# A change to a kernel

A Trainium2 kernel in raw Bass. Each change is traced through the code before it is run; then its result is given, and at the end why.

## The inputs

From the reference program:

~~~python
D_MODEL = 1024
BATCH = 1
SEQ = 512
DEPTH = 2
PLE_DIM = 256
MLA_HEADS = 8
MLA_NOPE = 64
MLA_ROPE = 32
MLA_V = 64
MLA_QK = MLA_NOPE + MLA_ROPE
MLA_Q_LORA = 384
MLA_KV_LORA = 128
ROPE_THETA = 10000.0
Q_BLOCK = 128
FNET_GROUPS = 4
GQA_Q_HEADS = 8
GQA_KV_HEADS = 2
GQA_GROUP = GQA_Q_HEADS // GQA_KV_HEADS
GQA_HEAD_DIM = 64
WINDOW = 128
WIN_BLOCK = 128
FFN_DIM = -(-8 * D_MODEL // (3 * 256)) * 256
RMS_EPS = 1e-6
IN_SPLITS = (MLA_Q_LORA, MLA_KV_LORA, MLA_ROPE,
             GQA_Q_HEADS * GQA_HEAD_DIM, GQA_KV_HEADS * GQA_HEAD_DIM, GQA_KV_HEADS * GQA_HEAD_DIM,
             D_MODEL, D_MODEL, D_MODEL)
IN_COLS = sum(IN_SPLITS)
HEAD_DIM = 64
A_HEADS = 8
B_HEADS = 4
DILATED_CONFIGS = ((128, 1), (512, 4), (2048, 16))
MAX_WINDOW = 2048
A_WIDTH = A_HEADS * HEAD_DIM
B_QK_WIDTH = B_HEADS * 2 * HEAD_DIM
B_V_WIDTH = B_HEADS * 2 * HEAD_DIM
ATTN_IN = 3 * A_WIDTH + 2 * B_QK_WIDTH + B_V_WIDTH
ATTN_OUT = A_WIDTH + B_V_WIDTH
LRU_WIDTH = D_MODEL
def setup_inputs(seed=0):
    out = dict(first_inputs(seed))
    for name, value in second_inputs(seed + 1).items():
        if name != "x":
            out[name + "_2"] = value
    return out
def setup_inputs(seed=0):
    import zlib
    import numpy as np
    out = dict(_drawn_inputs(seed))
    spreads = {}
    factors = {'mla_q_norm': 4.023,
     'gqa_sink': 5.316,
     'attn_norm_2': 6.695,
     'a_q_norm_2': 8.0,
     'a_k_norm_2': 8.0,
     'b_q_norm_2': 8.0,
     'b_k_norm_2': 8.0,
     'b_sub_norm_2': 8.0,
     'b_lam_q1_2': 7.848,
     'b_lam_k1_2': 8.0,
     'rec_norm_2': 8.0,
     'rec_conv_b_2': 5.307,
     'rec_gate_a_b_2': 58.297,
     'rec_gate_x_b_2': 56.971,
     'ffn_norm_2': 5.825,
     'ffn_conv_b_2': 8.0}
    for name, (base, spread) in spreads.items():
        noise = np.random.default_rng([zlib.crc32(name.encode()), seed]).standard_normal(out[name].shape)
        drawn = base * np.exp(spread * noise) if base else spread * noise
        out[name] = __import__('jax').numpy.asarray(drawn.astype(out[name].dtype))
    for name, factor in factors.items():
        out[name] = (out[name] * factor).astype(out[name].dtype)
    return out
~~~

## The kernel

This version passes the check below. Parts that the changes do not touch are left out, as marked.

~~~python
from contextlib import ExitStack
import numpy as np
import concourse.bass as bass
from concourse import mybir
P = 128
SEQ = 512
ST = SEQ // P
DM = 1024
DT = DM // P
LAYERS = 2
FFN1 = 2816
FT1 = FFN1 // P
FFN2 = 3 * DM
FT2 = FFN2 // P
MLA_H, MLA_QK, MLA_NOPE, MLA_ROPE, MLA_V = 8, 96, 64, 32, 64
Q_LORA, KV_LORA = 384, 128
QT = Q_LORA // P
HD = 64
# ... lines 19 to 27 left out
FGROUP = 256
FGROUPS = DM // FGROUP
UH = SEQ // 2 + 2
# ... lines 31 to 52 left out
    at, n = {}, 0
# ... lines 54 to 63 left out
    for name, tiles in names:
        at[name] = n
# ... lines 66 to 123 left out
class Stage:
# ... lines 125 to 127 left out
        self.kind, self.reps, self.units, self.tiles, self.per = kind, reps, units, tiles, per
        self.u0, self.t0, self.base = u0, t0, base
# ... lines 130 to 132 left out
        self.first, self.last, self.op, self.mode, self.heads, self.comps = first, last, op, mode, heads, comps
        self.out, self.l, self.proj, self.rope, self.qk, self.att = out, l, proj, rope, qk, att
        self.norm, self.taps = norm, taps
    def at(self, signal, k, r=0):
        return self.base.get(signal, 0) + r * self.per.get(signal, 0) + k
    def unit(self, j, r=0):
        return self.u0 + r * self.units + j
    def bank(self, k):
        return (self.t0 + k) % BANKS
    def use(self, k, r=0):
        return (self.t0 + k) // BANKS + r * (self.tiles // BANKS)
def plan():
    steps, count = [], {}
    at = [0, 0]
    def add(kind, reps=1, units=0, tiles=0, per=(), **opt):
        st = Stage(kind, reps, units, tiles, dict(per), u0=at[0], t0=at[1], base=dict(count), **opt)
        at[0] += reps * units
        at[1] += reps * tiles
        for k, v in st.per.items():
            count[k] = count.get(k, 0) + reps * v
        steps.append(st)
        return st
    def norm(rb, width, where="now"):
        return add("norm", per={k: 1 for k in ("norm_summed", "mean_square_ready", "factors_ready", "factors_spread", "factor_rows_ready")}, rb=rb, width=width, where=where)
    def operand(src, dst, gain, n, stat, y=None, gy=None, t=0, made=None):
        per = {"operand_hi_ready": n, "operand_ready": n}
# ... lines 159 to 162 left out
        return add("operand", per=per, src=src, dst=dst, gain=gain, n=n, stat=stat, y=y, gy=gy, t=t, made=made)
    def need(kt):
        return count["operand_ready"] - kt
    def branch(kt, src, first, last, op=None, norms=()):
        op, per = need(kt) if op is None else op, {"gate_ready": 2} | ({} if first else {"product_ready": 2})
        if last:
            per |= {"operand_hi_ready": 2, "operand_ready": 2}
        return add("branch", 4, 4, 4, per, kt=kt, src=src, first=first, last=last, op=op, norm=norms)
# ... lines 171 to 176 left out
        per = {}
# ... lines 178 to 181 left out
    def attention(mode, heads, comps, out, **opt):
        n = heads * comps * ST
        per = {k: n for k in ("scores_ready", "neg_max_ready", "exp_ready", "inverse_ready", "probs_ready", "probs_turned", "turned_copied")}
        per |= {"item_multiplied": n}
        per |= {"gqa": {"sink_exp_ready": n, "sink_added": n}, "mla": {"max_ready": n}, "dilated": {"bias_scaled": heads}, "diff": {"lambda_applied": n}}[mode]
# ... lines 187 to 190 left out
        return add("attention", tiles=heads, per=per, mode=mode, heads=heads, comps=comps, out=out, **opt)
    add("init", tiles=DT, per={"rows_turned": DT, "dft_hi_ready": 1, "dft_lo_ready": 1})
    for l in range(LAYERS):
        operand("X", "H", f"norm_mix_pre{l}", DT, True, **(dict(made=steps[0]) if l == 0 else {}), **(dict(y="YP", gy=f"norm_ple{l - 1}") if l else {}))
        op = need(DT)
        n = norm("X", DM, "inner")
        f = add("fourier", tiles=2 * ST + 2 * FGROUPS + 1, per={"channels_transformed": 8, "tokens_transformed": 9, "operand_hi_ready": 8, "dft_loaded": 32, "nyquist_cleared": 2, "nyquist_loaded": 16}, op=op, norm=n, l=l)
        if l == 0:
            add("tables1", per={"table_stepped": 16, "table_looked_up": 8})
        add("fourier_branch", units=2 * DT, tiles=3 * DT, per={"weights_folded": 2 * DT, "gate_ready": DT, "unfolded": DT, "product_ready": DT}, made=f)
        pr = add("proj", units=11, tiles=12, per={"keys_cleared": 1, "keys_copied": 4, "values_turned": 1})
        attention("gqa", GQA_H, 1, "OC", l=l, proj=pr)
        need_oc = need(GQA_H // 2)
        operand("CQ", "CQ", f"mla_q_norm{l}", QT, True, made=pr)
        nq = norm("Q", Q_LORA, "inner")
        operand("CQ", "CQ", f"mla_kv_norm{l}", 1, True, t=QT, made=pr)
        nk = norm("K", KV_LORA, "inner")
        need_cq = need(QT + 1)
        branch(GQA_H // 2, "OC", False, False, need_oc, (nq, nk))
        heads = add("mla_heads", units=5, tiles=20, per={"part_multiplied": 4 + 11}, op=need_cq)
        rp = add("rope", tiles=MLA_H + 1, per={"rope_rotated": 9, "cos_applied": 9, "rope_added": 9, "rope_keys_spread": 1}, proj=pr, heads=heads)
        attention("mla", MLA_H, 1, "OA", l=l, rope=rp)
        branch(MLA_H // 2, "OA", False, True)
        out_y("MG", DT, "YH")
        norm("Y", DM)
        operand("X", "H", f"norm_ffn_pre{l}", DT, True, y="YH", gy=f"norm_mix_post{l}")
        op = need(DT)
        n = norm("X", DM, "inner")
        add("swiglu", FT1 // 2, 4, 4, {"gate_ready": 2, "product_ready": 2, "operand_hi_ready": 2, "operand_ready": 2}, op=op, norm=n)
        out_y("F1", FT1, "YH")
        norm("Y", DM)
        add("ple_in", tiles=2, per={"ple_loaded": 16, "ple_turned": 2, "operand_hi_ready": 2, "operand_ready": 2}, l=l)
        operand("X", "H", None, DT, False, y="YH", gy=f"norm_ffn_post{l}")
        add("zero", per={"sum_cleared": 1})
        add("ple", 4, 4, 4, {"product_ready": 2, "square_ready": 2, "square_added": 2}, op=need(DT + 2))
        norm("Y", DM)
    operand("X", "H", "attn_norm_20", DT, True, y="YP", gy=f"norm_ple{LAYERS - 1}")
    op = need(DT)
    n = norm("X", DM, "inner")
# ... lines 230 to 236 stand in the diff
    residual("O2", DT, "ffn_norm_20")
    def conv_ffn(l, gain):
        op = need(DT)
        n = norm("X", DM, "inner")
        add("zero_u", per={"zeros_set": 1}, taps=3)
        add("conv_ffn", FT2 // 2, 4, 4, {"conv_begun": 4, "conv_tap_added": 8, "gate_ready": 2, "product_ready": 2, "operand_hi_ready": 2, "operand_ready": 2}, l=l, op=op, norm=n)
        residual("F2", FT2, gain)
    conv_ffn(0, "rec_norm_20")
    op = need(DT)
    n = norm("X", DM, "inner")
    add("zero_u", per={"zeros_set": 1}, taps=4)
    add("rec_conv", 2, 4, 4, {"conv_begun": 4, "conv_tap_added": 12, "operand_hi_ready": 4, "operand_ready": 4}, op=op, norm=n)
    add("rec_lru", units=2 + DT, tiles=3 * DT, per={"part_multiplied": 14, "gate_ready": DT, "decay_abs_ready": 1, "decay_exp_ready": 1, "decay_stepped": LP_STEPS, "decay_ready": 8, "tanh_ready": 8, "decay_squared": 8, "decay_rest_ready": 8,
# ... lines 250 to 252 left out
    add("out", tiles=8, per={"rows_turned": 8, "output_stored": 16 * ST})
    return steps
STEPS = plan()
def build(nc, wall, wnyq, xin, pin, posi, posc, cols, consts, gmask, dft, dftc, dil, lamv, out_):
    with ExitStack() as ctx:
# ... lines 258 to 268 left out
        X = place("X", [P, DT, SEQ])
# ... lines 270 to 272 left out
        HQ = place("HQ", [P, 16, SEQ], at=h_at)
# ... lines 274 to 285 left out
        RC = {k: place(f"RC{k}", [P, 16]) for k in "XYQK"}
        MX, NM, SM, RS, ES = (place(n, [P, 4]) for n in ("MX", "NM", "SM", "RS", "ES"))
# ... lines 288 to 302 left out
        def work(name, shape, at, dt=F32):
            return place(name, shape, dt, at=s_at + int(at * KB))
        XROWS = work("XROWS", [P, ST, DM], 0)
        POSI, POSC_I = work("POSI", [P, SEQ], 64, I32), work("POSC_I", [P, ST], 66, I32)
        POSF, POSC = work("POSF", [P, SEQ], 68), work("POSC", [P, ST], 70)
        ANG, TURN = work("ANG", [P, SEQ], 72), work("TURN", [P, SEQ], 74)
        GM, TDRAW = work("GM", [P, 3 * P], 76), work("TDRAW", [P, 2, FGROUP], 32)
        DFT, PG = work("DFT", [P, 2, ST, UH], 0), work("PG", [P, ST, FGROUPS, FGROUP], 9)
        OBH, OBL = work("OBH", [P, DT, UH], 25, F32R), work("OBL", [P, DT, UH], 33.5, F32R)
        WF, WN, NY = work("WF", [P, FOLDED, 2 * FGROUPS * P], 42), work("WN", [P, DM], 50), work("NY", [P, UH], 54)
        MG = work("MG", [P, DT, SEQ], 80)
        CQ, QC, K2 = work("CQ", [P, 4, SEQ], 0), work("QC", [P, 4, SEQ], 30), work("K2", [P, 4, SEQ], 38)
        VCT, VR, KRAW = work("VCT", [P, SEQ], 58), work("VR", [P, ST, P], 60), work("KRAW", [P, SEQ], 12)
        RBQ, RBK = work("RBQ", [P, SEQ], 8), work("RBK", [P, SEQ], 10)
        PT, BT = work("PT", [P, TURNED, SEQ], 14), work("BT", [P, 2, ST, 3 * P], 46)
        CQH, CQL = work("CQH", [P, 4, SEQ], 14, F32R), work("CQL", [P, 4, SEQ], 22, F32R)
        QA, KA, VA = work("QA", [P, MLA_H, SEQ], 30), work("KA", [P, MLA_H, SEQ], 46), work("VA", [P, ST, SEQ], 0)
        OCH, OCL = work("OCH", [P, 4, SEQ], 62, F32R), work("OCL", [P, 4, SEQ], 70, F32R)
        OAH, OAL = work("OAH", [P, 4, SEQ], 62, F32R), work("OAL", [P, 4, SEQ], 70, F32R)
        MGH, MGL = work("MGH", [P, DT, SEQ], 14, F32R), work("MGL", [P, DT, SEQ], 30, F32R)
        F1H, F1L = work("F1H", [P, FT1, SEQ], 0, F32R), work("F1L", [P, FT1, SEQ], 44, F32R)
        POH, POL, PROWS = work("POH", [P, 2, SEQ], 0, F32R), work("POL", [P, 2, SEQ], 4, F32R), work("PROWS", [P, ST, PLE], 8)
        YP = work("YP", [P, DT, SEQ], 16)
        QKV, PT2 = work("QKV", [P, ST, 3 * DM], 0), work("PT2", [P, TURNED, SEQ], 48)
# ... lines 327 to 332 stand in the diff
        RT, IT = work("RT", [P, DT, SEQ], 64), work("IT", [P, DT, SEQ], 80)
        DECAY = work("DECAY", [P, DT, SEQ], 32)
        ROH, ROL = work("ROH", [P, DT, SEQ], 16, F32R), work("ROL", [P, DT, SEQ], 48, F32R)
        YROWS = work("YROWS", [P, ST, DM], 0)
        pair = {"H": (HH, HL), "OB": (OBH, OBL), "OC": (OCH, OCL), "OA": (OAH, OAL), "MG": (MGH, MGL), "CQ": (CQH, CQL),
                "F1": (F1H, F1L), "O2": (O2H, O2L), "F2": (F2H, F2L), "RO": (ROH, ROL)}
        source = {"X": X, "CQ": CQ, "YH": YH, "YP": YP}
        RB = {"X": RBX, "Y": RBY, "Q": RBQ, "K": RBK}
        ps = [ctx.enter_context(nc.psum_tensor(f"ps{b}", [P, SEQ], F32)) for b in range(8)]
        score_ps, turn_ps, stat_ps = ps[4:6], ps[6:8], ps[7]
        raw = [sem(f"raw{s}") for s in range(SLOTS)]
        wt_hi, wt_lo = sem("wt_hi"), sem("wt_lo")
        unit_used = sem("unit_used")
        bank_free = [sem(f"bank_free{b}") for b in range(BANKS)]
# ... lines 347 to 350 left out
        S = {}
# ... lines 352 to 355 left out
        for st in STEPS:
            for name in st.per:
                sig(name)
        def repeat(e, st, body, peel=0):
# ... lines 360 to 378 left out
        def half(h, n=HD):
            return slice((h % 2) * n, (h % 2) * n + n)
# ... lines 381 to 385 left out
        def _(sp):
# ... lines 387 to 390 left out
            with sp.Fori(0, left) as i:
                for s in range(SLOTS):
                    sp.wait_ge(unit_used, i * SLOTS + s + 1)
                    sp.dma_start(WRAW[:, s, :], wall[bass.ds((i + 1) * SLOTS + s, 1)].rearrange("o p n -> (o p) n"))\
                      .then_inc(raw[s], 16)
            for u in range(SLOTS + left * SLOTS, NU):
                sp.wait_ge(unit_used, u - SLOTS + 1)
                sp.dma_start(WRAW[:, u % SLOTS, :], wall[u]).then_inc(raw[u % SLOTS], 16)
        @block.tensor
        def _(pe):
# ... lines 401 to 406 left out
            def tile(st, j, k, r, src, kt, k0=0, ready=None, start=True, stop=True):
# ... lines 408 to 417 left out
                mm.then_inc(unit_used, 1)
            def norm(st):
# ... lines 420 to 429 left out
            def init(st):
# ... lines 431 to 439 left out
            def fourier(st):
# ... lines 441 to 475 left out
            def fourier_branch(st):
                f = st.made
                for n in range(DT):
# ... lines 479 to 496 left out
                    mm.then_inc(unit_used, 1)
            def branch(st):
                def body(r):
                    for j in range(4):
# ... lines 501 to 504 left out
                        if isinstance(r, int) and r == 0 and j < len(st.norm):
                            norm(st.norm[j])
# ... lines 507 to 515 left out
            def mla_heads(st):
                hi, lo = pair["CQ"]
                k = 0
                for j in range(4):
                    weights(st.unit(j))
                    s = st.unit(j) % SLOTS
                    for c in range(2):
# ... lines 523 to 529 left out
                        mm.then_inc(S["part_multiplied"] if c == 0 else unit_used, 1)
# ... lines 531 to 539 left out
                for t in range(ST):
# ... lines 541 to 547 left out
                    pe.matmul(o, hi[:, QT, at], wlo, start=False, stop=True).then_inc(S["part_multiplied"] if t < ST - 1 else unit_used, 1)
                    k += 1
            def rope(st):
# ... lines 551 to 561 left out
            def attention(st):
                mode = st.mode
                items = attention_items(st)
                pt = PT if mode in ("gqa", "mla") else PT2
                def operands(h, c, t):
                    a, b = spans(mode, t)
                    at, ks = slice(t * P, (t + 1) * P), slice(a * P, b * P)
                    if mode == "gqa":
                        kv = h // (GQA_H // 2)
                        return QC[:, h // 2, at], K2[:, 2 * kv + h % 2, ks]
# ... lines 572 to 579 stand in the diff
                    if mode == "mla":
                        return VA[:, kt, h // 2 * P:(h // 2 + 1) * P]
                    if mode == "dilated":
                        return QKV[:, kt, 4 * SEQ + h // 2 * P:4 * SEQ + (h // 2 + 1) * P]
                    return QKV[:, kt, 5 * SEQ + h * P:5 * SEQ + (h + 1) * P]
                pe.wait_ge(S["factor_rows_ready"], st.at("factor_rows_ready", 0))
                if mode == "gqa":
# ... lines 587 to 592 stand in the diff
                for i in range(len(items) + DEPTH + 1):
                    if i < len(items):
                        h, c, t = items[i]
                        free = "exp_ready" if mode == "mla" else "scores_read"
                        if i >= 2:
                            pe.wait_ge(S[free], st.at(free, i - 1))
                        else:
                            if st.at("exp_ready", 0) > 0:
                                pe.wait_ge(S["exp_ready"], st.at("exp_ready", 0))
                        if mode == "dilated":
                            pe.wait_ge(bank_free[st.qk.bank(h // 2)], st.qk.use(h // 2) + 1)
                            pe.wait_ge(bank_free[st.qk.bank(4 + h // 2)], st.qk.use(4 + h // 2) + 1)
                        if mode == "diff":
                            pe.wait_ge(bank_free[st.qk.bank(8 + h)], st.qk.use(8 + h) + 1)
                            pe.wait_ge(bank_free[st.qk.bank(12 + h)], st.qk.use(12 + h) + 1)
# ... lines 608 to 641 left out
            def loop_h(st):
                def body(r):
                    first = isinstance(r, int) and r == 0
                    for j in range(4):
                        tile(st, j, j, r, pair["H"], DT, ready=st.op if first and j == 0 and st.norm is not None else None)
                        if first and j == 0 and st.norm is not None:
                            norm(st.norm)
                repeat(pe, st, body, 1)
            def qkv(st):
                def body(r):
                    first = isinstance(r, int) and r == 0 and st.norm is not None
                    for m in range(st.units // 2):
# ... lines 654 to 670 left out
                        mm.then_inc(unit_used, 2)
                        if first and m == 0:
                            norm(st.norm)
                repeat(pe, st, body, 1)
            def qk_norm(st):
                for f in range(16):
                    pe.wait_ge(bank_free[st.bank(f)], st.use(f))
                    pe.wait_ge(S["qk_normed"], st.at("qk_normed", (f // 4) * 4 + 4))
                    c0 = f * P
                    for s in range(ST):
                        mm = pe.transpose(ps[st.bank(f)][:, s * P:(s + 1) * P], QKV[:, s, c0:c0 + P], IDENT[:, :])
                    mm.then_inc(S["qk_turned"], 1)
            def sub_norm(st):
# ... lines 684 to 714 left out
            def rec_lru(st):
                k = 0
                for j in range(2):
                    weights(st.unit(j))
                    s = st.unit(j) % SLOTS
                    for n in range(DT):
# ... lines 721 to 723 left out
                        three(ps[st.bank(k)][:, :], (slice(None), s, slice(n * P, (n + 1) * P)), XRH[:, n, :], XRL[:, n, :],
                              True, True).then_inc(S["part_multiplied"] if n < DT - 1 else unit_used, 1)
# ... lines 726 to 738 left out
            does = dict(init=init, fourier=fourier, fourier_branch=fourier_branch, branch=branch, proj=proj, mla_heads=mla_heads, rope=rope,
                        attention=attention, out_y=out_y, residual=out_y, swiglu=loop_h, conv_ffn=loop_h, rec_conv=loop_h, qkv=qkv, qk_norm=qk_norm, sub_norm=sub_norm, ple_in=ple_in, ple=ple,
# ... lines 741 to 747 left out
        def _(act):
            def split_of(st, j, r=0):
# ... lines 750 to 753 left out
                if isinstance(r, int) and n + r * st.units in FOLDS:
                    f = FOLDS[n + r * st.units]
                    act.wait_ge(S["weights_folded"], 2 * f + 2)
                    act.activation(WHI[:, s, :], WF[:, f % FOLDED, :], ACT.Copy).then_inc(wt_hi, 1)
# ... lines 758 to 760 left out
                act.activation(WHI[:, s, :], WRAW[:, s, :], ACT.Copy).then_inc(wt_hi, 1)
# ... lines 762 to 766 left out
            def init(st):
# ... lines 768 to 773 left out
                act.activation(TDH[:, :, :], TDRAW[:, :, :], ACT.Copy).then_inc(S["dft_hi_ready"], 1)
# ... lines 775 to 785 left out
            def operand(st):
# ... lines 787 to 793 left out
                for i in range(st.n):
# ... lines 795 to 797 left out
                    scale = dict(scale=col(st.gain, i)) if st.gain else {}
                    act.activation(hi[:, t, :], src[:, t, :], ACT.Copy, **scale).then_inc(S["operand_hi_ready"], 1)
                    if st.stat:
                        square(st, src[:, t, :], i)
            def norm(st):
                act.wait_ge(S["factors_spread"], st.at("factors_spread", 1))
                act.activation(RB[st.rb][:, :], stat_ps[:, :], ACT.Copy).then_inc(S["factor_rows_ready"], 1)
            def fourier(st):
# ... lines 806 to 809 left out
                if st.u0 == 0:
                    for u in range(AHEAD):
                        if u in FOLDS:
                            act.wait_ge(S["weights_folded"], 2 * FOLDS[u] + 2)
                            act.activation(WHI[:, u, :], WF[:, FOLDS[u] % FOLDED, :], ACT.Copy).then_inc(wt_hi, 1)
                        else:
                            act.wait_ge(raw[u], 16)
                            act.activation(WHI[:, u, :], WRAW[:, u, :], ACT.Copy).then_inc(wt_hi, 1)
                for k in range(2 * ST):
                    pair_, s = k // ST, k % ST
                    act.wait_ge(S["channels_transformed"], st.at("channels_transformed", k + 1))
                    act.activation(PG[:, s, 2 * pair_:2 * pair_ + 2, :], ps[st.bank(k)][:, :].rearrange("p (g n) -> p g n", g=2),
                                   ACT.Copy, scale=RC["X"][:, s:s + 1]).then_inc(bank_free[st.bank(k)], 1)
                for i in range(2 * FGROUPS):
                    k = COLS_EVEN + i
                    act.wait_ge(S["tokens_transformed"], st.at("tokens_transformed", i + 1))
                    act.activation(OBH[:, i, :], ps[st.bank(k)][:, 0:UH], ACT.Copy).then_inc(S["operand_hi_ready"], 1)
                k = NYQUIST
                act.wait_ge(S["tokens_transformed"], st.at("tokens_transformed", 9))
                act.activation(NY[0:FGROUPS, :], ps[st.bank(k)][0:FGROUPS, 0:UH], ACT.Copy).then_inc(bank_free[st.bank(k)], 1)
            def fourier_branch(st):
                for n in range(DT):
# ... lines 832 to 836 left out
                    act.wait_ge(unit_used, st.unit(2 * n + 1) + 1)
                    if n >= 2:
                        act.wait_ge(bank_free[st.bank(k - 7)], st.use(k - 7) + 1)
                    act.activation(TM[:, n % 2, 0:UH], ps[st.bank(k)][:, 0:UH], ACT.Copy).then_inc(bank_free[st.bank(k)], 1)
# ... lines 841 to 852 left out
            def proj(st):
                for j in range(11):
                    act.wait_ge(unit_used, st.unit(j))
# ... lines 856 to 859 left out
            def mla_heads(st):
                for j in range(4):
                    act.wait_ge(unit_used, st.unit(j))
                    split_of(st, j)
                act.wait_ge(unit_used, st.unit(4))
                split_of(st, 4)
                for t in range(ST):
# ... lines 867 to 869 left out
                    else:
                        act.wait_ge(unit_used, st.unit(4) + 1)
                    act.activation(VA[:, t, :], ps[st.bank(k)][:, :], ACT.Copy, scale=RC["K"][:, t:t + 1])\
                       .then_inc(bank_free[st.bank(k)], 1)
            def rope(st):
                act.wait_ge(S["rope_added"], st.at("rope_added", 1))
                src = KRAW[MLA_NOPE:MLA_QK, :].rearrange("p (o s) -> p o s", o=1).to_broadcast([MLA_ROPE, MLA_H, SEQ])
                act.activation(KA[MLA_NOPE:MLA_QK, :, :], src, ACT.Copy).then_inc(S["rope_keys_spread"], 1)
            def attention(st):
# ... lines 879 to 882 left out
                for i in range(len(items) + DEPTH):
                    if i < len(items):
# ... lines 885 to 889 left out
                        if mode == "mla":
                            if i >= 4:
                                act.wait_ge(S["probs_turned"], st.at("probs_turned", i - 3))
                            act.activation(SG[:, s, 0:w], score_ps[i % 2][:, 0:w], ACT.Exp, bias=NM[:, s:s + 1],
                                           scale=MLA_QK ** -0.5, accum_out=SM[:, s:s + 1]).then_inc(S["exp_ready"], 1)
# ... lines 895 to 908 left out
                    if mode != "diff":
                        for p in range(st.heads // 2):
                            if i == min((2 * p + 2) * ST + DEPTH + 3, len(items) + DEPTH - 1):
                                act.wait_ge(bank_free[st.bank(2 * p)], st.use(2 * p) + 1)
                                act.wait_ge(bank_free[st.bank(2 * p + 1)], st.use(2 * p + 1) + 1)
                                act.activation(hi[:, p, :], TM[:, p % 2, :], ACT.Copy).then_inc(S["operand_hi_ready"], 1)
            def out_y(st):
                n = st.units // 4
                def body(r):
                    for j in range(st.units):
                        k = j // n
                        act.wait_ge(unit_used, st.unit(j if j % n == n - 1 else j - 1, r) + 1)
                        if j % n == n - 1:
                            act.wait_ge(S["square_added"], st.at("square_added", k - 1, r))
                            act.activation(tile_of(r * 4 + k, source[st.y]), ps[st.bank(k)][:, :], ACT.Copy)
# ... lines 924 to 926 left out
            def residual(st):
                n = st.units // 4
                def body(r):
                    for j in range(st.units):
                        k = j // n
                        if j % n == n - 1 and st.gain:
# ... lines 933 to 935 left out
                            act.activation(tile_of(t, HH), tile_of(t, X), ACT.Copy, scale=col(st.gain, t)).then_inc(S["operand_hi_ready"], 1)
                            act.activation(SQ[:, k % 2, :], tile_of(t, X), ACT.Square).then_inc(S["square_ready"], 1)
                        else:
                            act.wait_ge(unit_used, st.unit(j, r))
                        split_of(st, j, r)
                repeat(act, st, body, 0 if st.u0 + st.reps * st.units + AHEAD < NU else st.reps)
            def swiglu(st):
                def body(r):
                    for j in range(4):
# ... lines 945 to 947 left out
                        else:
                            act.wait_ge(S["product_ready"], st.at("product_ready", 1 + j // 2, r))
                            act.activation(tile_of(r * 2 + j // 2, F1H), TM[:, j // 2, :], ACT.Copy).then_inc(S["operand_hi_ready"], 1)
                        split_of(st, j, r)
                repeat(act, st, body)
            def ple_in(st):
                act.dma_start(PROWS[:, :, :], pin[st.l].rearrange("o (s p) d -> p (o s) d", p=P)).then_inc(S["ple_loaded"], 16)
                for t in range(2):
                    act.wait_ge(S["ple_turned"], st.at("ple_turned", t + 1))
                    act.activation(TM[:, t, :], ps[st.bank(t)][:, :], ACT.Copy).then_inc(bank_free[st.bank(t)], 1)
                    act.wait_ge(bank_free[st.bank(t)], st.use(t) + 1)
                    act.activation(POH[:, t, :], TM[:, t, :], ACT.Copy).then_inc(S["operand_hi_ready"], 1)
            def ple(st):
                def body(r):
                    for j in range(4):
                        k = j // 2
                        act.wait_ge(unit_used, st.unit(j, r) + 1)
                        if j % 2 == 0:
                            act.wait_ge(S["product_ready"], st.at("product_ready", k - 1, r))
                        act.activation(SG[:, j, :], ps[st.bank(j)][:, :], ACT.Sigmoid if j % 2 else ACT.Copy)\
# ... lines 968 to 978 left out
            def qkv(st):
                def body(r):
                    for m in range(st.units // 2):
                        split_of(st, 2 * m, r)
                        for s in range(ST):
# ... lines 984 to 986 left out
                            if s == 2:
                                act.wait_ge(unit_used, st.unit(2 * m + 1, r) + 1)
                            c = (st.n + r * 2 + m) * 2 * P
                            dst = QKV[:, s, c:c + 2 * P] if isinstance(c, int) else QKV[:, s, bass.ds(c, 2 * P)]
                            a = act.activation(dst, ps[st.bank(k)][:, (s % 2) * 2 * P:(s % 2 + 1) * 2 * P], ACT.Copy,
                                               scale=RC["X"][:, s:s + 1])
# ... lines 993 to 1002 left out
                                c0 = (n // 4) * SEQ
                                act.activation(SQ[:, n % 2, :], QKV[:, n % 4, c0:c0 + SEQ], ACT.Square).then_inc(S["qk_square_ready"], 1)
                repeat(act, st, body)
            def qk_norm(st):
                for k in range(BANKS):
                    act.wait_ge(bank_free[st.bank(k)], st.use(k))
                act.wait_ge(S["qk_factors_stepped"], st.at("qk_factors_stepped", 1))
                act.activation(VQ[:, :], VQ[:, :], ACT.Sqrt).then_inc(S["qk_factors_stepped"], 1)
# ... lines 1011 to 1017 stand in the diff
                    act.activation(PT2[:, h, :], UB[:, h, :], ACT.Square).then_inc(S["out_square_ready"], 1)
                for h in range(DIFF_H):
                    act.wait_ge(bank_free[st.bank(h)], st.use(h) + 1)
                    act.activation(O2H[:, 4 + h, :], UB[:, h, :], ACT.Copy).then_inc(S["operand_hi_ready"], 1)
            def conv_tail(st, k, r, w, bias, taps):
                act.wait_ge(bank_free[st.bank(k)], st.use(k, r) + 1)
                act.activation(SG[:, k, :], U[:, k, taps - 1:taps - 1 + SEQ], ACT.Identity, scale=w, bias=bias).then_inc(S["conv_begun"], 1)
            def conv_ffn(st):
                def body(r):
                    for j in range(4):
# ... lines 1028 to 1032 left out
                        else:
                            act.wait_ge(S["product_ready"], st.at("product_ready", 1 + j // 2, r))
                            act.activation(tile_of(r * 2 + j // 2, F2H), SG[:, j, :], ACT.Copy).then_inc(S["operand_hi_ready"], 1)
                        split_of(st, j, r)
                repeat(act, st, body)
            def rec_conv(st):
                def body(r):
                    for j in range(4):
# ... lines 1041 to 1043 left out
                        act.activation(tile_of(t, XRH), tile_of(t, XR), ACT.Copy).then_inc(S["operand_hi_ready"], 1)
                        split_of(st, j, r)
                repeat(act, st, body)
            def rec_lru(st):
                act.wait_ge(S["decay_abs_ready"], st.at("decay_abs_ready", 1))
                act.activation(LR[:, 1, :], LR[:, 0, :], ACT.Exp, scale=-1.0).then_inc(S["decay_exp_ready"], 1)
                for j in range(2):
                    dst, bias = ((RT, "rec_gate_a_b_20"), (IT, "rec_gate_x_b_20"))[j]
                    for n in range(DT):
# ... lines 1053 to 1055 left out
                        else:
                            act.wait_ge(unit_used, st.unit(j) + 1)
# ... lines 1058 to 1061 left out
                for n in range(DT):
                    if n == 0:
                        act.wait_ge(bank_free[st.bank(15)], st.use(15) + 1)
                    act.activation(DECAY[:, n, :], RT[:, n, :], ACT.Exp, scale=LR[:, 3, n:n + 1]).then_inc(S["decay_ready"], 1)
                    act.activation(RT[:, n, :], RT[:, n, :], ACT.Tanh, scale=LR[:, 3, n:n + 1]).then_inc(S["tanh_ready"], 1)
# ... lines 1067 to 1072 left out
                for n in range(DT):
                    act.wait_ge(S["decay_rest_ready"], st.at("decay_rest_ready", n + 1))
                    act.activation(RT[:, n, :], RT[:, n, :], ACT.Sqrt, scale=-1.0).then_inc(S["root_ready"], 1)
                split_of(st, 5)
                for n in range(DT + 1):
# ... lines 1078 to 1080 left out
                    if n:
                        act.wait_ge(S["product_ready"], st.at("product_ready", n))
                        act.activation(ROH[:, n - 1, :], GG[:, n - 1, :], ACT.Copy).then_inc(S["operand_hi_ready"], 1)
                    if n < 4:
                        split_of(st, 6 + n)
            def out(st):
                for k in range(DT):
                    s, hf = k // 2, k % 2
                    act.wait_ge(S["rows_turned"], st.at("rows_turned", k + 1))
                    act.activation(YROWS[:, s, hf * SEQ:(hf + 1) * SEQ], ps[st.bank(k)][:, :], ACT.Copy)\
# ... lines 1091 to 1097 left out
            does = dict(init=init, tables1=tables1, operand=operand, norm=norm, fourier=fourier, fourier_branch=fourier_branch, branch=branch, proj=proj, mla_heads=mla_heads,
                        rope=rope, attention=attention, out_y=out_y, residual=residual, swiglu=swiglu, ple_in=ple_in,
                        ple=ple, tables2=tables2, qkv=qkv, qk_norm=qk_norm, sub_norm=sub_norm, conv_ffn=conv_ffn,
                        rec_conv=rec_conv, rec_lru=rec_lru, out=out)
            for st in STEPS:
                if st.kind in does:
                    does[st.kind](st)
        @block.vector
        def _(dve):
            def init(st):
# ... lines 1108 to 1144 left out
            def operand(st):
# ... lines 1146 to 1166 left out
            def norm(st):
# ... lines 1168 to 1196 left out
            def fourier(st):
# ... lines 1198 to 1206 left out
            def fourier_branch(st):
                mid = SEQ // 2
                dve.wait_ge(S["factor_rows_ready"], st.at("factor_rows_ready", 0))
                for n in range(DT):
                    fold_of(st, 2 * n)
                    dve.wait_ge(unit_used, st.unit(2 * n) + 1)
# ... lines 1213 to 1231 left out
            def branch(st):
                dve.wait_ge(S["factor_rows_ready"], st.at("factor_rows_ready", 0))
                def body(r):
                    for j in range(4):
                        dve.wait_ge(unit_used, st.unit(j, r) + 1)
# ... lines 1237 to 1247 left out
            def proj(st):
# ... lines 1249 to 1254 left out
                for k in range(len(dst)):
                    dve.wait_ge(unit_used, st.unit(k) + 1)
# ... lines 1257 to 1265 left out
                dve.wait_ge(unit_used, st.unit(10) + 1)
                scaled(st, 10, 0, KRAW[MLA_NOPE:MLA_QK, :], ps[st.bank(10)][0:MLA_ROPE, :], RBX[0:MLA_ROPE, :])
            def mla_heads(st):
                for h in range(MLA_H):
                    if h % 2 == 0:
                        dve.wait_ge(S["part_multiplied"], st.at("part_multiplied", h // 2 + 1))
                    else:
                        dve.wait_ge(unit_used, st.unit(h // 2) + 1)
# ... lines 1274 to 1278 left out
            def rope(st):
# ... lines 1280 to 1287 left out
            def attention(st):
                mode = st.mode
                items = attention_items(st)
                for i in range(len(items) + DEPTH + 1):
# ... lines 1292 to 1332 left out
                    for h in range(st.heads):
                        if i == min(((h + 1) * st.comps) * ST + DEPTH + 2, len(items) + DEPTH):
# ... lines 1335 to 1341 left out
                            dve.tensor_copy(TM[half(h), (h // 2) % 2, :], ps[st.bank(h)][rows, :]).then_inc(bank_free[st.bank(h)], 1)
# ... lines 1343 to 1354 left out
            def residual(st):
                n = st.units // 4
                def body(r):
                    for k in range(4):
                        t = r * 4 + k
                        dve.wait_ge(unit_used, st.unit(n * k + n - 1, r) + 1)
# ... lines 1361 to 1366 left out
            def swiglu(st):
                dve.wait_ge(S["factor_rows_ready"], st.at("factor_rows_ready", 0))
                def body(r):
                    for j in range(4):
                        k = j // 2
                        dve.wait_ge(unit_used, st.unit(j, r) + 1)
# ... lines 1373 to 1415 left out
            def qk_norm(st):
                dve.wait_ge(S["qk_square_summed"], st.at("qk_square_summed", 0))
                dve.tensor_scalar(VQ[:, :], VQ[:, :], 1.0 / HD, EPS, ALU.mult, ALU.add).then_inc(S["qk_factors_stepped"], 1)
                dve.wait_ge(S["qk_factors_stepped"], st.at("qk_factors_stepped", 2))
                dve.reciprocal(VQ[:, :], VQ[:, :]).then_inc(S["qk_factors_stepped"], 1)
                dve.wait_ge(S["qk_factors_stepped"], st.at("qk_factors_stepped", 3))
                for n in range(16):
                    c, s = n // 4, n % 4
                    c0 = c * SEQ
                    v = QKV[:, s, c0:c0 + SEQ].rearrange("p (a c) -> p a c", c=HD)
                    f = VQ[:, n * 8:(n + 1) * 8].rearrange("p (a o) -> p a o", o=1).to_broadcast([P, 8, HD])
                    dve.tensor_tensor(v, v, f, ALU.mult).then_inc(S["qk_normed"], 1)
            def sub_norm(st):
# ... lines 1429 to 1447 left out
            def conv_ffn(st):
                dve.wait_ge(S["factor_rows_ready"], st.at("factor_rows_ready", 0))
                dve.wait_ge(S["zeros_set"], st.at("zeros_set", 0))
                def body(r):
                    for j in range(4):
                        t = r * 2 + j // 2
                        c = t + (FT2 if j % 2 else 0)
                        dve.wait_ge(unit_used, st.unit(j, r) + 1)
# ... lines 1456 to 1463 left out
            def rec_conv(st):
                dve.wait_ge(S["factor_rows_ready"], st.at("factor_rows_ready", 0))
                dve.wait_ge(S["zeros_set"], st.at("zeros_set", 0))
                def body(r):
                    for j in range(4):
                        t = r * 4 + j
                        dve.wait_ge(unit_used, st.unit(j, r) + 1)
# ... lines 1471 to 1475 left out
            def rec_lru(st):
# ... lines 1477 to 1506 left out
                for k in range(DT):
                    dve.wait_ge(unit_used, st.unit(2 + k) + 1)
# ... lines 1509 to 1520 left out
            does = dict(init=init, tables1=tables1, operand=operand, norm=norm, zero=zero, fourier=fourier, fourier_branch=fourier_branch, branch=branch, proj=proj,
# ... lines 1522 to 1524 left out
            for st in STEPS:
                if st.kind in does:
                    does[st.kind](st)
        @block.gpsimd
        def _(pool):
# ... lines 1530 to 1540 left out
            def init(st):
                pool.wait_ge(cst, 3)
            def fourier(st):
                pool.memset(WN[:, :], 0.0).then_inc(S["nyquist_cleared"], 1)
                pool.memset(NY[:, :], 0.0).then_inc(S["nyquist_cleared"], 1)
                if st.u0 == 0:
# ... lines 1547 to 1550 left out
            def units(st):
# ... lines 1552 to 1554 left out
                last = st.u0 + st.reps * st.units + AHEAD >= NU
                repeat(pool, st, body, st.reps if last or st.kind == "ple" else 0)
            def operand(st):
# ... lines 1558 to 1574 left out
            def norm(st):
                pool.wait_ge(S["mean_square_ready"], st.at("mean_square_ready", 1))
                pool.tensor_tensor(RC[st.rb][:, 0:ST], VAR[:, 0:ST], NEGH[:, 0:ST], ALU.pow).then_inc(S["factors_ready"], 1)
            def rope(st):
                at = slice(MLA_NOPE, MLA_QK)
                pool.wait_ge(wt_lo, st.u0 + AHEAD)
# ... lines 1581 to 1585 left out
            def attention(st):
                def bias_of(h):
# ... lines 1588 to 1595 left out
                    elif st.mode != "mla":
                        n = h if st.mode == "dilated" else DIL_H + h
                        slope = -float(np.float32(2.0 ** (-8.0 * (n + 1) / (DIL_H + DIFF_H))))
                        row = 0 if st.mode == "dilated" else 2
                        pool.tensor_scalar(BT2[:, h % 2, :], DIL[:, row, :], slope, 1.0, ALU.mult, ALU.mult)\
                            .then_inc(S["bias_ready" if st.mode == "diff" else "bias_scaled"], 1)
                        if st.mode == "dilated":
                            pool.wait_ge(S["bias_scaled"], st.at("bias_scaled", h + 1))
                            pool.tensor_tensor(BT2[:, h % 2, :], BT2[:, h % 2, :], DIL[:, 1, :], ALU.add).then_inc(S["bias_ready"], 1)
                per_head = st.comps * ST
                bias_of(0)
                for n, (h, c, t) in enumerate(attention_items(st)):
                    if n % per_head == 0 and h + 1 < st.heads:
                        bias_of(h + 1)
                    a, b = spans(st.mode, t)
                    done = "lambda_applied" if st.mode == "diff" else "inverse_ready"
# ... lines 1612 to 1621 stand in the diff
                elif st.units:
                    units(st)
def packed_weights(inputs):
    w = np.zeros((NU, P, BLOCKS * P), np.float32)
    for n, (name, layer, r0, rows, c0, cols) in enumerate(UNITS):
        a = inputs[name.split()[0]][layer]
        if rows == 0:
            w[n] = a.transpose(1, 0, 2).reshape(P, BLOCKS * P)
# ... lines 1630 to 1653 left out
def tables():
# ... lines 1655 to 1666 left out
    n, half = np.arange(SEQ), np.arange(UH)
    ang = 2 * np.pi * ((n[:, None] * half[None, :]) % SEQ) / SEQ
    scale = 1.0 / np.sqrt(SEQ * FGROUP)
    dft = np.stack([np.cos(ang), np.where(half % (SEQ // 2) == 0, 0.0, np.sin(ang))])
    dft = (dft * scale).astype(f)
# ... lines 1672 to 1676 left out
    seen = (delta >= 0) * ((delta <= P) * 1 + (delta % 4 == 0) * 1 + (delta % 16 == 0) * 1)
    dil = np.stack([np.where(seen > 0, delta, MASKED), np.log(np.maximum(seen, 1)), np.where(delta >= 0, delta, MASKED)], 1).astype(f)
    return consts, gmask, dft, dftc, dil
def kernel(**inputs):
# ... lines 1681 to 1686 left out
    arrays = dict(wall=packed_weights(inputs), wnyq=np.ascontiguousarray(inputs["w_branch_b"][:, P::FGROUP, :]), xin=inputs["x"], pin=inputs["p"], posi=pos,
# ... lines 1688 to 1695 left out
~~~

## The check

Each version is built for the chip and then run in the instruction-level simulator with its race detector on. The run must end, and the outputs must be finite and agree with the reference within bounds. A version can fail by a data race, a semaphore race, a deadlock, NaN or inf, wrong values, a read of memory that it has not written, or a refusal by the build. The simulator fills memory that was never written with NaN and refuses most reads of bytes that still belong to an earlier tile. The race detector takes semaphore waits and drains, with what follows from them, as order. Queue order serves between TensorE's matmuls and transposes, except in the row-tile case below; on another engine it does not order a compute instruction's write after an earlier compute instruction's read, whatever the distance. It also counts as data races, when nothing orders them, two engines on one PSUM bank and 32-partition quadrant, reads included; two matmuls from different row tiles of one tiling mode into one bank and quadrant; and two Pool instructions in which different Q7 cores both read or both write the same 16 partitions, the cores being counted from each operand's start partition. A wait on an engine's compute instruction covers its earlier compute instructions. Most reads of SBUF or PSUM bytes last written under another tensor's name are refused, padding included.

## Change 1, to the kernel above

~~~diff
--- before.py
+++ after.py
@@ -230,7 +230,7 @@
     add("tables2", per={"tables_loaded": 32, "tables_stepped": 7, "lambda_exp_ready": 1})
     add("qkv", 4, 4, 4, {"part_multiplied": 2}, op=op, norm=n)
     add("qkv", 1, 8, 8, {"part_multiplied": 4, "qk_square_ready": 16, "qk_square_summed": 16}, n=8, op=op)
-    qk = add("qk_norm", tiles=16, per={"qk_factors_stepped": 3, "qk_normed": 16, "qk_turned": 16})
+    qk = add("qk_norm", tiles=16, per={"qk_factors_stepped": 3, "qk_normed": 16, "qk_turned": 16, "qk_keys_cleared": 4})
     attention("dilated", DIL_H, 1, "O2", l=0, qk=qk)
     diff = attention("diff", DIFF_H, 2, "U", l=0, qk=qk)
     add("sub_norm", tiles=4, att=diff, per={"out_square_ready": 4, "out_squares_summed": 1, "out_mean_ready": 1, "out_factors_ready": 1, "out_factors_spread": 4, "operand_hi_ready": 4, "operand_ready": 4})
@@ -327,6 +327,7 @@
         BT2 = work("BT2", [P, 2, SEQ], 96)
         VQ = work("VQ", [P, P], 48)
         O2H, O2L = work("O2H", [P, DT, SEQ], 64, F32R), work("O2L", [P, DT, SEQ], 80, F32R)
+        KAX, KBX = work("KAX", [P, 4, SEQ], 72), work("KBX", [P, 4, SEQ], 88)
         F2H, F2L = work("F2H", [P, FT2, SEQ], 0, F32R), work("F2L", [P, FT2, SEQ], 48, F32R)
         GG, XR = work("GG", [P, DT, SEQ], 0), work("XR", [P, DT, SEQ], 16)
         XRH, XRL = work("XRH", [P, DT, SEQ], 32, F32R), work("XRL", [P, DT, SEQ], 48, F32R)
@@ -572,8 +573,8 @@
                     if mode == "mla":
                         return QA[0:MLA_QK, h, at], KA[0:MLA_QK, h, ks]
                     if mode == "dilated":
-                        return HQ[half(h), h // 2, at], HQ[half(h), 4 + h // 2, ks]
-                    return HQ[half(c), 8 + h, at], HQ[half(c), 12 + h, ks]
+                        return HQ[:, h // 2, at], KAX[:, h // 2, ks] if h % 2 else HQ[:, 4 + h // 2, ks]
+                    return HQ[:, 8 + h, at], KBX[:, h, ks] if c else HQ[:, 12 + h, ks]
                 def values(h, kt):
                     if mode == "gqa":
                         return VR[:, kt, :]
@@ -587,6 +588,8 @@
                     pe.wait_ge(bank_free[st.proj.bank(11)], st.proj.use(11) + 1)
                     pe.wait_ge(bank_free[st.proj.bank(7)], st.proj.use(7) + 1)
                     pe.wait_ge(S["keys_copied"], st.proj.at("keys_copied", 4))
+                if mode == "dilated":
+                    pe.wait_ge(S["qk_keys_cleared"], st.qk.at("qk_keys_cleared", 4))
                 if mode == "mla":
                     pe.wait_ge(S["rope_added"], st.rope.at("rope_added", 9))
                     pe.wait_ge(S["rope_keys_spread"], st.rope.at("rope_keys_spread", 1))
@@ -1011,7 +1014,14 @@
                 for f in range(16):
                     act.wait_ge(S["qk_turned"], st.at("qk_turned", f + 1))
                     g = (GQ[:, 0:1], col("a_k_norm_20"), GQ[:, 1:2], col("b_k_norm_20"))[f // 4]
-                    act.activation(HQ[:, f, :], ps[st.bank(f)][:, :], ACT.Copy, scale=g).then_inc(bank_free[st.bank(f)], 1)
+                    if f == 4:
+                        act.wait_ge(S["qk_keys_cleared"], st.at("qk_keys_cleared", 4))
+                    if f // 4 % 2 == 0:
+                        act.activation(HQ[:, f, :], ps[st.bank(f)][:, :], ACT.Copy, scale=g).then_inc(bank_free[st.bank(f)], 1)
+                        continue
+                    second = (KAX if f < 8 else KBX)[half(1), f % 4, :]
+                    act.activation(HQ[half(0), f, :], ps[st.bank(f)][half(0), :], ACT.Copy, scale=g[half(0), :])
+                    act.activation(second, ps[st.bank(f)][half(1), :], ACT.Copy, scale=g[half(1), :]).then_inc(bank_free[st.bank(f)], 1)
             def sub_norm(st):
                 for h in range(DIFF_H):
                     act.wait_ge(bank_free[st.att.bank(h)], st.att.use(h) + 1)
@@ -1612,10 +1622,14 @@
                     pool.wait_ge(S[done], st.at(done, n + 1))
                     p = SG[:, n % 4, 0:(b - a) * P]
                     pool.tensor_scalar(p, p, RS[:, n % 4:n % 4 + 1], 1.0, ALU.mult, ALU.mult).then_inc(S["probs_ready"], 1)
+            def qk_norm(st):
+                pool.wait_ge(unit_used, st.u0)
+                for keys in (HQ[half(1), 4:8, :], HQ[half(1), 12:16, :], KAX[half(0), :, :], KBX[half(0), :, :]):
+                    pool.memset(keys, 0.0).then_inc(S["qk_keys_cleared"], 1)
             def sub_norm(st):
                 pool.wait_ge(S["out_mean_ready"], st.at("out_mean_ready", 1))
                 pool.tensor_tensor(RC["Y"][:, :], VAR[:, :], NEGH[:, :], ALU.pow).then_inc(S["out_factors_ready"], 1)
-            does = dict(init=init, fourier=fourier, operand=operand, norm=norm, rope=rope, attention=attention, sub_norm=sub_norm)
+            does = dict(init=init, fourier=fourier, operand=operand, norm=norm, rope=rope, attention=attention, qk_norm=qk_norm, sub_norm=sub_norm)
             for st in STEPS:
                 if st.kind in does:
                     does[st.kind](st)
~~~

### Trace

1. The diff, hunk by hunk.
- plan: `qk_norm` gains the signal `qk_keys_cleared`, 4 increments.
- work area: new fp32 tensors `KAX` [P, 4, SEQ] at 72 KiB and `KBX` at 88 KiB, 8 KiB each.
- PE `operands`: queries become full 128-partition slices of `HQ`; keys come from `HQ` for even h or c = 0, from `KAX` or `KBX` otherwise.
- PE `attention`: dilated mode waits for `qk_keys_cleared` at 4.
- ACT `qk_norm`: waits for `qk_keys_cleared` at f = 4; key tiles f = 4..7 and 12..15 are copied in two halves from bank `st.bank(f)`; the `bank_free` increment moves to the second copy.
- Pool: new `qk_norm` waits on `unit_used` at `st.u0`, then runs four memsets.

2. Are the scores unchanged? `half(0)` is 0:64 and `half(1)` is 64:128. For dilated h = 0 the query is `HQ[:, 0, at]` and the key is `HQ[:, 4, ks]`, whose upper half is zero, so only head 0 contributes. For h = 1 the key is `KAX[:, 0, ks]`: lower half zero, upper half copied at f = 4 (`f % 4` = 0). For h = 7 the key is `KAX[:, 3]`, from f = 7. For diff h = 3, c = 1 the key is `KBX[:, 3]`, from f = 15. The query tiles f = 0..3 and 8..11 are written whole and are finite, so the zero half adds zero. The indices agree with the old ones.

3. Bytes of the new tensors. One `[P, 1, SEQ]` fp32 tile is 2 KiB per partition. `O2H` spans 64 to 80 KiB and `O2L` 80 to 96 KiB. `KAX` (72 to 80) lies on `O2H[:, 4:8]`, and `KBX` (88 to 96) on `O2L[:, 4:8]`. `QKV` spans 0 to 48 (4 × 3072 × 4 bytes = 48 KiB), `PT2` and `VQ` start at 48, and `BT2` at 96. The work area does not grow.
Can dilated output overwrite keys still in use? ACT writes `hi[:, p, :]` for p in `range(st.heads // 2)`; the key tiles `h // 2` run over 0..3, so p = 0..3, bytes 64 to 72, below `KAX`. The write of the low part is in lines left out.

4. When is `O2H[:, 4 + h]` written over `KAX`? In ACT `sub_norm`, after `act.wait_ge(bank_free[st.bank(h)], st.use(h) + 1)`. Before that ACT waited on `bank_free[st.att.bank(h)]` for the diff outputs, which follow from diff matmuls on PE. The Trainium skill's page "TensorE: Matmul & The Clock Gate" states that matmuls start and end in program order, so the dilated score matmuls that read `KAX` have ended. The first loop of `sub_norm` covers all four heads, including the last reader of `KBX`. The writer of `O2L[:, 4:8]` is in lines left out. `O2H[:, 4 + h, :]` is rewritten whole under its own name before `residual("O2", ...)` reads it, which settles the naming rule for `O2H`.

5. Do the `HQ` memsets overtake the last reads of the H operand? `HQ` is placed `at=h_at`, and the `qkv` matmuls read the operand pair of `op`. `st.u0` of `qk_norm` is the total of all earlier units, since `add` sets `u0=at[0]`. The last `qkv` unit pair ends in `mm.then_inc(unit_used, 2)`, so `pool.wait_ge(unit_used, st.u0)` passes only when the last `qkv` matmul has completed, and that covers the earlier PE instructions. The writers of the H pair precede those matmuls through the operand-ready wait on `op`. That wait line closes the hazard.

6. Earlier users of 72 to 80 and 88 to 96 KiB: `OCL`/`OAL` (70 to 78), `F1L` (44 to 88), `MG` (80 to 96), and `ANG`, `TURN`, `GM` from the start. All belong to the two layers before, and their readers feed, through the operand chain, into the `qkv` matmuls that Pool waited for. The accesses of `tables2` are in lines left out.

7. The four memsets against each other on Pool. The rule counts a race when different Q7 cores write the same 16 partitions, the cores counted from each operand's start partition. Memsets 1 and 2 start at partition 64 and write 64..127; counted from the start, core 0 takes 64..79 in both. Memsets 3 and 4 start at partition 0 and write 0..63, disjoint from the first two. Among the four there is no such pair.

8. The memsets against Pool neighbours. The previous Pool step is `units` of the last `qkv`, whose body is left out; the signal `wt_lo` and `WRAW` indicate full-width weight work. The next is `attention` with `bias_of(0)`: `pool.tensor_scalar(BT2[:, h % 2, :], DIL[:, row, :], ...)`, starting at partition 0, where partitions 64..79 fall to core 4. Memset 1 writes partitions 64..79 with core 0. So different cores write the same 16 partitions. Is there an order between them? The Trainium skill's page "GPSIMD Engine Reference" warns that consecutive Pool instructions are no barrier between cores. Pool executes no wait on `qk_keys_cleared` after the memsets. The head of `bias_of` is left out, but it comes from the passing version and the diff does not touch it, so it cannot wait on the new signal; only an explicit drain, or a wait that follows from ACT at f ≥ 4 or from dilated PE work, would order it. For h = 0 the bias must be ready before the scores are read, and `BT2[:, 0]` has no earlier attention user in this stage, so neither such a wait nor a drain is indicated. By the wording of the rule, which names partitions and not bytes, memset 1 or 2 and the first `BT2` write form an unordered pair.

9. The same question backwards. The `units` body issues splits `AHEAD` units in advance, into the attention-output weights. Their `wt_lo` increments are not consumed by PE before `unit_used` reaches `st.u0`, because those units come later. A full-width write from partition 0 just before memset 1 is therefore not covered by that wait either. The body is not printed, so this supports step 8 without deciding it.

10. Semaphores. ACT waits for 4 at f = 4, before its first write to `KAX[half(1)]` and `HQ[half(0), 4]`. Pool depends only on `unit_used`, so no cycle forms. Every wait is at the full count of 4 from one engine. `bank_free` still gets one increment per f, on the second copy, which covers the first. PE in diff mode is covered by its earlier dilated wait on the same queue.

11. Legality. ACT operands start at partition 0 or 64 with 64 partitions, with input, output and `g[half(1), :]` aligned. Both copies read one bank from one engine. Pool touches SBUF only. The score matmuls now use all 128 rows, which removes row tiles.

12. Weighing. Values, counts, space and cross-engine order hold. The remaining fault is step 8: the memsets that start at partition 64 have no wait between them and the neighbouring Pool writes that start at partition 0. The doubt is whether the rule also needs overlapping bytes, in which case the version passes. Taking the rule as stated, the forecast is a data race on Pool in `qk_norm`.

Verdict before the run: it fails with a data race (chance of passing: 42 in 100).

### Result

The version failed with a data race.

~~~text
RaceCondition: Serialization hazard (Pool instruction with Q7 core 4 writing SBUF partitions 64-79 then Pool instruction with Q7 core 0 writing SBUF partitions 64-79): the earlier instruction is Pool instruction #646 and engine Pool is only synchronized with Pool instructions through #643 when the current instruction issues; two Q7 cores both reading, or both writing, the same 16 SBUF partitions at the same time can corrupt data and hang the Pool engine (seen on trn2 hardware). Make the Pool engine wait for the earlier instruction's completion before it issues the current one.
Earlier instruction:
I-21281 :  PL TensorTensor wait:S[wt_hi]>=339 out=[dt.float32r@WLO_55_set+2048:[[4096, 128], [1, 1024]]] in=[dt.float32@WRAW_54_set+2048:[[4096, 128], [1, 1024]], dt.float32@WHI_56_set+2048:[[4096, 128], [1, 1024]]] op=AluOpType.subtract  update:S[wt_lo]++1
Current instruction:
I-21283 :  PL Memset wait:S[unit_used]>=336 out=[dt.float32@HQ_53_set+526336:[[8192, 64], [1, 2048]]] mode=Const constant=0  update:S[qk_keys_cleared]++1
~~~

## Trying a fix

Step 9 found this pair: the `WLO` subtraction, #646, writes partitions 64-79 with core 4, the first `HQ` memset with core 0; Pool is synchronized through #643. `unit_used` at 336 omits `wt_lo` 339. Step 8's pair with `BT2` needs a second wait.

~~~diff
--- before.py
+++ after.py
@@ -1625,6 +1625,8 @@
             def qk_norm(st):
                 pool.wait_ge(unit_used, st.u0)
+                pool.wait_ge(wt_lo, st.u0 + AHEAD)
                 for keys in (HQ[half(1), 4:8, :], HQ[half(1), 12:16, :], KAX[half(0), :, :], KBX[half(0), :, :]):
                     pool.memset(keys, 0.0).then_inc(S["qk_keys_cleared"], 1)
+                pool.wait_ge(S["qk_keys_cleared"], st.at("qk_keys_cleared", 4))
             def sub_norm(st):
                 pool.wait_ge(S["out_mean_ready"], st.at("out_mean_ready", 1))
~~~

The `wt_lo` wait copies the form in Pool `rope` and should ask for 339, which the reported subtraction supplies, so it closes the entry side. The wait for four clears closes the exit before `BT2`. Both wait on earlier Pool work, so no cycle forms and no space is added. What remains is a hidden fault of `KAX` or `KBX` against left-out lines, such as those of `tables2` or the low-part writes. A pass is likely. Chance of passing: 86 in 100.

The patched version passed the check.

The run confirms that the two waits together pass; the patched version was not run on a chip. The patch cures the fault: the `wt_lo` wait puts the split before the first clear. That the `BT2` pair "needs a second wait" was not tested alone, and the head of `bias_of` is left out. By the order of the clears, a count of 2 would cover the two that start at partition 64, though that was not run; waiting for 4 also puts the `KAX` and `KBX` clears before `bias_of(0)`, which start at partition 0 as the `BT2` write does.

## Why change 1 failed

The rule stands in the check and in the message: it goes by partitions, with cores counted from each operand's start partition, and not by bytes or tensor names. The weight split also stands in the passing kernel. There `qk_norm` put no Pool instruction after it, so no clear that starts at partition 64 followed. The message says that such a pair can corrupt data and hang the Pool engine, as seen on trn2.

The trace in hindsight. The mechanism was right, but the lead pair was not the one reported. Step 8 put first the memset against the later `BT2` write; the run stopped on step 9's pair, which step 9 called only support. Step 9's reasoning holds. Steps 8 and 9 rested on left-out lines: the head of `bias_of` and the body of `units`. The result settles step 12's doubt: `WLO` and `HQ` are different tensors, and the rule fired anyway. No run reported the `BT2` pair; the patched version orders it with its wait for `qk_keys_cleared`, so the runs leave open whether it would have been reported by itself.

To carry over. When a change adds a Pool compute instruction or moves an operand's start partition, compare its core-to-partition mapping with those of the Pool instructions before and after it, whatever tensors they touch. Where different cores would both read or both write the same 16 partitions, check that Pool has waited for the earlier instruction before it issues the later one, including work issued ahead of the consumer.
